# A change to a kernel

A Trainium2 kernel in raw Bass. Each change is traced through the code before it is run; then its result is given, and at the end why.

## The inputs

From the reference program:

~~~python
D_MODEL = 1024
BATCH = 1
SEQ = 256
DEPTH = 1
CHUNK = 64
PLE_DIM = 256
EPS = 1e-6
D_SGU = 1024
SGU_BLOCK = 128
SGU_HEADS = 8
SGU_HEAD_DIM = D_SGU // SGU_HEADS
D_CONV = 1024
CONV_WIDTH = 31
D_POOL = 1024
POOL_WINDOWS = (2, 4, 8, 16)
POOL_GROUPS = len(POOL_WINDOWS)
POOL_GROUP_DIM = D_POOL // POOL_GROUPS
N_BRANCH = 3
D_IN = 2 * D_SGU + 2 * D_CONV + D_POOL + N_BRANCH * D_MODEL
SPLITS = (2 * D_SGU, 2 * D_SGU + 2 * D_CONV, 2 * D_SGU + 2 * D_CONV + D_POOL)
D_FF = -(-8 * D_MODEL // (3 * 256)) * 256
DEPTH_2 = 2
N_MIXERS = 2
N_RET_LAYERS = (DEPTH_2 + 1) // 2
N_MLA_LAYERS = DEPTH_2 // 2
DN_ALPHA = (2.0 * DEPTH_2) ** 0.25
DN_BETA = (8.0 * DEPTH_2) ** -0.25
LN_EPS = 1e-5
ROPE_BASE = 10000.0
RET_HEADS = 4
RET_DK = D_MODEL // RET_HEADS
RET_DV = 2 * RET_DK
RET_HK = RET_HEADS * RET_DK
RET_HV = RET_HEADS * RET_DV
RET_IN = 2 * RET_HK + 2 * RET_HV
RET_CHUNK = 128
MLA_HEADS = 8
MLA_NOPE = 128
MLA_ROPE = 64
MLA_VDIM = 128
MLA_Q_RANK = 384
def setup_inputs(seed=0):
    out = dict(first_inputs(seed))
    for name, value in second_inputs(seed + 1).items():
        if name != "x":
            out[name + "_2"] = value
    return out
def setup_inputs(seed=0):
    import zlib
    import numpy as np
    out = dict(_drawn_inputs(seed))
    spreads = {}
    factors = {'g_sgu_v': 3.093,
     'b_sgu_v': 7.964,
     'b_dw': 3.241,
     'b_conv_ln': 7.104,
     'ret_gn_g_2': 8.0,
     'ret_gn_b_2': 8.0,
     'mla_q_norm_2': 8.0,
     'mla_kv_norm_2': 8.0,
     'peer_u_2': 2.939}
    for name, (base, spread) in spreads.items():
        noise = np.random.default_rng([zlib.crc32(name.encode()), seed]).standard_normal(out[name].shape)
        drawn = base * np.exp(spread * noise) if base else spread * noise
        out[name] = __import__('jax').numpy.asarray(drawn.astype(out[name].dtype))
    for name, factor in factors.items():
        out[name] = (out[name] * factor).astype(out[name].dtype)
    return out
~~~

## The kernel

This version passes the check below. Parts that the changes do not touch are left out, as marked.

~~~python
import math
from contextlib import ExitStack, contextmanager
import concourse.bass as bass
from concourse import mybir
FP32 = mybir.dt.float32
I32 = mybir.dt.int32
U32 = mybir.dt.uint32
ALU = mybir.AluOpType
ACT = mybir.ActivationFunctionType
AX = mybir.AxisListType
P = 128
D = 1024
S = 256
KT = D // P
# ... lines 15 to 18 left out
PAD = CONV - 1
# ... lines 20 to 27 left out
HEADS, TOPK, NKEYS = 8, 16, 128
EXPERTS = NKEYS * NKEYS
LOWEST = -3.0e38
RING = 8
# ... lines 32 to 46 left out
BANKS = 4
# ... lines 48 to 79 left out
class Chain:
# ... lines 81 to 87 left out
    def link(self, ins):
        self.n += 1
        ins.then_inc(self.sem, 1)
        self.eng.wait_ge(self.sem, self.n if self.i is None else self.n + self.i * self.per)
    def step(self, ins):
        self.n += 1
        ins.then_inc(self.sem, 1)
# ... lines 95 to 97 left out
    def link_alone(self, ins):
        self.link(ins)
        if self.i is not None:
            self.eng.sem_inc(self.plain, 1)
class Turns:
# ... lines 103 to 116 left out
    def bank(self):
        return self.banks[self.n % BANKS]
    def wait_full(self):
        self.wait(self.full[self.n % BANKS], self.n // BANKS + 1)
# ... lines 121 to 124 left out
    def wait_free(self):
        self.wait(self.free[self.n % BANKS], self.n // BANKS)
    def wait_stored(self, use):
        self.wait(self.free[use % BANKS], use // BANKS + 1)
    def release(self, ins):
        ins.then_inc(self.free[self.n % BANKS], 1)
        self.n += 1
    def filled(self, ins):
        ins.then_inc(self.full[self.n % BANKS], 1)
        self.n += 1
# ... lines 135 to 142 left out
def build(nc, stream, first_heads, ret_out_held, keys, cols, rows, x_cm, p_cm, sgu_wt, rcnt_in, positions, decay, uv0, uv1, out):
    ctx = ExitStack()
    with ctx:
# ... lines 146 to 156 left out
        X1 = sb("x1", [P, KT, S])
# ... lines 158 to 160 left out
        def region(tile, n, t=S, dt=None):
            a = AR[:, int(tile * S):int(tile * S) + n * t].rearrange("p (k t) -> p k t", t=t)
            return a if dt is None else a.bitcast(dt)
        RS, MU, QTM = (region(117 + j, 1)[:, 0, :] for j in range(3))
        PADH = region(0, KT, PAD + S)
# ... lines 166 to 168 left out
        PA = region(26, 2, ZPAD + S)
        PB = region(28.5, 2, ZPAD + S)
        POOLED = region(31, KT)
        POOLMIX = region(39, KT)
        U = region(47, KT)
        VT = region(55, TT, D)
        AIN = region(63, KT)
        GATES = [region(71 + KT * u, 2 * TT, 2 * S) for u in range(3)]
        SPLIT_X, SPLIT_C, SPLIT_P = (region(at, 4 * STEPS, P) for at in (63, 17, 95))
        BRANCHES = [region(at, 2 * TT, 2 * S) for at in (103, 39, 55)]
        MERGED = region(9, KT)
        RC = region(103, 4)
        SG = region(107, 4)
        WS = AR[:, 111 * S:115 * S].rearrange("p (h i) -> p h i", i=P)
        PT = region(115, 2)
        F = region(0, FT)
        MO = region(31, KT)
        PL = region(39, KT)
        SPLIT = region(47, 4 * STEPS, P)
        GA, GB, UA, UB = (AR[:, (63 + 2 * j) * S:(65 + 2 * j) * S] for j in range(4))
        FTM = region(71, TT, 2 * S)
        SPLIT_F = region(75, 2 * FT, P)
        FO = region(97, 2 * TT, 2 * S)
        QK = region(0, 16)
        V = region(16, TT, 2048)
        GTM = region(32, TT, 2048)
        SPLIT_R = region(48, 4 * STEPS, P)
        NORM_G = X0[:, :, :].rearrange("p k t -> p (k t)").rearrange("p (a d) -> p a d", d=D)
        NORM_B = RO
        DEC = region(80, 8)
        PR = region(88, 8)
        YN = region(64, 8, RET_DV)
        YG = region(48, 16)
        HELDW = AR[:, 0:2 * TILES * P].rearrange("p (b a n) -> p b a n", a=TILES, n=P)
        COS, SIN = region(97, 2), region(99, 2)
        RA, RB = region(101, 2), region(103, 2)
        DIFF = region(105, 2)
        DNEG = region(107, 2)
        POSF, ANG, TURN = (region(117 + j, 1) for j in range(3))
# ... lines 208 to 214 stand in the diff
        QR = region(82, 4)
        KN = region(26, KT)
        VM = region(34, TT, D)
        PS = region(64, 2 * MLA_HEADS)
        PTT = region(92, 8)
        OM = region(48, MLA_HEADS)
        KRM = region(86, 2)
        QP = region(88, 4)
        G = region(0, RING, 2 * D)
        SCO = region(64, 2 * HEADS * TT, NKEYS)
        QT = region(80, 2)
        RESIDENT_W = [region(at, TILES, P) for at in (72, 82, 90)]
        HTM = region(101, TT, D)
        MIX1 = region(56, 2, D)
        DG = region(109, RING, P)
        SK = region(113, 2, NKEYS)
        SL = region(114, 2, NKEYS)
        CA = region(115, 1)
        CB = region(116, 1)
        OH = region(117, 2)
        KEYS = SC[:, :, :].rearrange("p k t -> p (k t)").rearrange("p (j n) -> p j n", n=NKEYS)
        X1W = X1[:, :, :].rearrange("p k t -> p (k t)").rearrange("p (a b) -> p a b", b=P)
        IOTA16 = sb("iota16", [P, TOPK])
        IOTAI = sb("iota16_int", [P, TOPK], I32)
        M16 = sb("top_per_side", [P, 2, TOPK])
        I16 = sb("index_per_side", [P, 2, TOPK], U32)
        IF16 = sb("index_per_side_float", [P, 2, TOPK])
        T16 = sb("top_pairs", [P, TOPK])
        P16 = sb("place_of_pairs", [P, TOPK], U32)
        AB = sb("place_halves", [P, 2, TOPK], U32)
        ABF = sb("place_halves_float", [P, 2, TOPK])
        EI = sb("expert_halves", [P, 2, TOPK])
        EIDX = sb("expert_index", [P, 2, TOPK], I32)
        LAST_F = sb("last_expert", [P, 1])
        LAST_I = sb("last_expert_halves", [P, 2], I32)
        NM = sb("minus_top", [P, 1])
        EX = sb("exp_top", [P, 2, TOPK])
        ES = sb("exp_sum", [P, 2])
        GT = sb("gate", [P, 2, TOPK])
# ... lines 254 to 326 left out
        angles_ready, sines_ready = sem("angles_ready"), sem("sines_ready")
# ... lines 328 to 380 left out
        def _(pe):
# ... lines 382 to 384 left out
            def tile(i, width=1):
                b, at = divmod(t[0], TILES)
                first = at == 0
                if first:
                    if i is None:
                        pe.wait_ge(w_full[b % SLOTS], 16 * (b // SLOTS + 1))
                    else:
                        pe.wait_ge(w_full[b % SLOTS], 16 * (b // SLOTS + 1) + i * 16)
                t[0] += width
                w = WR[:, b % SLOTS, at:at + width, :]
                return w, ((b - 1) % SLOTS if first else None)
            def entered(ins, slot):
                if slot is not None:
                    ins.then_inc(w_free[slot], 1)
            def seven_step(unit, j, x, split, x_there=None, split_there=None, bank_there=None, aux_there=None, between=None):
                _, steps, w = SEVEN_UNITS[unit]
                step = SEVEN_STEP0[unit] + j
                b, slot = tile(None, w // 32)
# ... lines 403 to 414 left out
                for at, q in enumerate(order):
# ... lines 416 to 431 left out
                    if at == 0:
                        entered(last, slot)
# ... lines 434 to 454 left out
            def output_tile(x, kt, half, i=None, ready=None):
                for k in range(kt):
                    if ready:
                        ready(k)
                    w, slot = tile(i)
                    last = nc.tensor.matmul(ring.bank()[:, half * S:(half + 1) * S], w[:, 0, :], x[:, k, :],
                                            start=(k == 0), stop=(k == kt - 1))
                    entered(last, slot)
                return last
            def pairs(x, kt, tiles, halves_ready=None, i=None):
                for o in range(tiles):
                    if o % 2 == 0:
                        ring.wait_free()
                    last = output_tile(x, kt, o % 2, i, halves_ready if o == 0 else None)
                    if o % 2 or o == tiles - 1:
                        ring.filled(last)
            def token_major(x, kt, chunks, i=None):
                for _ in range(chunks):
# ... lines 473 to 478 left out
                    for k in range(kt):
                        w, slot = tile(i, 4)
                        w = w.rearrange("p a b -> p (a b)")
                        for tt, bank in enumerate((b0, b1)):
                            last = nc.tensor.matmul(bank[:, :], x[:, k, tt * P:(tt + 1) * P], w,
                                                    start=(k == 0), stop=(k == kt - 1))
                            if tt == 0:
                                entered(last, slot)
                                if k == kt - 1:
                                    ring.filled(last)
                    ring.filled(last)
# ... lines 490 to 495 left out
            def need_input():
                n["inp"] += 1
                pe.wait_ge(input_ready, n["inp"])
            def need_half(k):
                if k % (KT // 2) == 0:
                    need_input()
# ... lines 502 to 532 left out
            pairs(X1, KT, 8, need_half)
            pairs(X1, KT, 8)
            pairs(X1, KT, 8)
            pairs(X1, KT, 8)
            token_major(X1, KT, 2)
            pe.wait_ge(pooled_ready, 1)
            for g in range(4):
                pairs(POOLED[:, 2 * g:2 * g + 2, :], 2, 2)
# ... lines 541 to 545 left out
            for u in range(3):
                for j in range(STEPS):
                    seven_step(u, j, X1, SPLIT_X, sums_from(0) if u == 0 else None, None,
# ... lines 549 to 555 left out
            need_input()
# ... lines 557 to 611 left out
            for unit in range(FFN_UNITS):
                for j in range(STEPS):
                    seven_step(FFN_IN + unit, j, X1, SPLIT, (lambda j: pe.wait_ge(x_scaled, j + 1)) if unit == 0 else None,
# ... lines 615 to 626 left out
            pairs(PT, 2, 8)
# ... lines 628 to 633 left out
            pairs(X0, KT, 8, need_x)
# ... lines 635 to 638 left out
            loop(pairs, 2, X1, KT, 8, need_gated)
# ... lines 640 to 642 left out
            for u in range(2):
                for j in range(STEPS):
                    seven_step(RET_G + u, j, X1, SPLIT_R, None, 2 * STEPS + FT // 2 if u == 0 else None,
                               rotated_out if u == 0 and j == 0 else None)
            need_input()
# ... lines 648 to 656 left out
            for u in range(2):
                for j in range(STEPS):
                    seven_step(VALUES + u, j, X1, SPLIT_R, None, None, None,
# ... lines 660 to 673 left out
            def turn(e):
                pe.wait_ge(yn_ready, 2 * (e + 1))
                for c in range(4):
# ... lines 677 to 682 left out
                    if c % 2:
                        ring.filled(last)
# ... lines 685 to 695 left out
            def add_residual(c, tt, stop):
                for j in range(4):
                    last = nc.tensor.matmul(AUX[2 * tt + c][:, j * P:(j + 1) * P],
                                            X1[:, 4 * c + j, tt * P:(tt + 1) * P], ALPHA_I[:, :], start=False, stop=stop and j == 3)
# ... lines 700 to 730 left out
            def key_scores(head, tiles=(0, 1)):
# ... lines 732 to 738 left out
                ring.filled(last)
            def turn_tokens(tt, half, count, opens=False):
# ... lines 741 to 747 left out
                ring.filled(last)
            def early_weights(head):
                return QW[:, head, :, :] if head < 2 else X1W
            def first_queries(ready):
# ... lines 752 to 758 left out
                ring.filled(last)
            def early_step(head, tt, k):
# ... lines 761 to 765 left out
                if k == KT - 1:
                    ring.filled(last)
            def turn_queries():
# ... lines 769 to 772 left out
                ring.filled(last)
# ... lines 774 to 832 left out
            def weigh_slot(layer, tt, s, count, closes=False):
# ... lines 834 to 836 left out
                slot = s % RING
                for c in range(2):
                    last = nc.tensor.matmul(AUX[2 * tt + c][:, :], DG[:, slot, :],
                                            G[:, row(layer, slot), D + c * 512:D + (c + 1) * 512], start=False, stop=closes)
# ... lines 841 to 843 left out
            def query_step(layer, u, s):
                if s == 0:
                    ring.wait_free()
                if u < RESIDENT:
                    if s == 0:
                        pe.wait_ge(resident_loaded[u], 16 * (layer + 1))
                    w, slot = RESIDENT_W[u][:, s:s + 1, :], None
                else:
                    w, slot = tile(None)
# ... lines 853 to 855 left out
                entered(last, slot)
                if s == TOPK - 1:
                    ring.filled(last)
# ... lines 859 to 870 left out
                            ring.wait_stored(ring.n - 1)
                            key_scores(u + AHEAD - 1)
                        if u < HEADS - AHEAD:
                            two = 2 * (s - 2 * FIRST)
                            for k in range(3) if u and s == 2 else () if s < (2 if u else 2 * FIRST) else \
                                    (s,) if u else (two, two + 1):
                                query_step(layer, u, k)
                        else:
                            head = u - (HEADS - AHEAD)
                            if 3 <= s < 7:
                                early_step(head, 1, 2 * s - 6)
                                early_step(head, 1, 2 * s - 5)
                            elif s == 8:
                                turn_queries()
                            elif s == 10:
                                ring.wait_stored(ring.n - 1)
                                key_scores(head, (1,))
                with pe.Fori(0, HEADS - 1) as i:
                    for s in range(TOPK):
                        weigh_slot(layer, 1, s, base + HEADS * TOPK + s + 1 + i * TOPK)
                for s in range(TOPK):
                    weigh_slot(layer, 1, s, base + (UNITS - 1) * TOPK + s + 1, s == TOPK - 1)
                    if layer == 0 and s in (3, 6):
                        turn_output(0, s // 3 - 1)
            def turn_output(tt, half):
                pe.wait_ge(tokens_normed, 2 * tt + half + 1)
                ring.wait_free()
                for k in range(4):
                    at = (4 * half + k) * P
                    last = nc.tensor.transpose(ring.bank()[:, k * P:(k + 1) * P], HTM[:, tt, at:at + P], IDENT[:, :])
                ring.filled(last)
            among = peer(0, YG, 16, out0, [(1, 0), (1, 1)],
                         [(1, k) for k in range(2, 16)] + [(0, k) for k in range(8)])
            experts(0, among)
            turn_output(1, 0)
            turn_output(1, 1)
            ring.wait_stored(ring.n - 4)
            ring.wait_stored(ring.n - 3)
            def need_h(k):
                if k < KT // 2:
# ... lines 911 to 923 stand in the diff
            pe.wait_ge(packed_even, 16 * 4)
            pe.wait_ge(packed_odd, 16 * 4)
            stored_by_evacuation(8)
            out1 = t[0] // TILES
            def score(e):
                if e >= 2:
                    pe.wait_ge(mla_exp, 2 * (e - 1))
                for qt in range(TT):
                    o = AUX[e % 2][:, qt * S:(qt + 1) * S]
                    first = nc.tensor.matmul(o, QN[:, e, qt * P:(qt + 1) * P], KN[:, e, :], start=True, stop=False)
                    if e == 0 and qt == 0:
                        first.then_inc(w_free[(out1 - 1) % SLOTS], 1)
                    last = nc.tensor.matmul(o, QP[:, e // 2, qt * P:(qt + 1) * P], KRM[:, e % 2, :],
                                            start=False, stop=True)
                last.then_inc(mla_scored, 1)
            def turn_probs(e):
                pe.wait_ge(mla_prob, e + 1)
                if e >= 2:
                    pe.wait_ge(mla_probs_cm, e - 1)
                for kt in range(TT):
                    for qt in range(TT):
                        at = kt * S + qt * P
                        last = nc.tensor.transpose(AUX[2 + e % 2][:, at:at + P], PS[:, 2 * e + qt, kt * P:(kt + 1) * P],
                                                   IDENT[:, :])
                last.then_inc(mla_turned, 1)
            def weigh_values(e):
                pe.wait_ge(mla_probs_cm, e + 1)
                if e % 2 == 0:
                    ring.wait_free()
                for kt in range(TT):
                    last = nc.tensor.matmul(ring.bank()[:, (e % 2) * S:(e % 2 + 1) * S], VM[:, kt, e * P:(e + 1) * P],
                                            PTT[:, (2 * e + kt) % 8, :], start=(kt == 0), stop=(kt == 1))
                if e % 2:
                    ring.filled(last)
            for e in range(MLA_HEADS + 3):
                if e < MLA_HEADS:
                    score(e)
                if 0 <= e - 2 < MLA_HEADS:
                    turn_probs(e - 2)
                if e >= 3:
# ... lines 964 to 981 left out
        def _(pool):
# ... lines 983 to 1006 left out
            for j in range(STEPS):
                split(X1, SPLIT_X, j)
# ... lines 1009 to 1061 left out
            for layer in range(2):
# ... lines 1063 to 1068 left out
                def gather(s, columns, table, index, signal):
                    pool.indirect_dma_start(
                        G[:, row(layer, s % RING), columns], None, table, bass.IndirectOffsetOnAxis(ap=index, axis=0),
# ... lines 1072 to 1098 left out
        def _(act):
# ... lines 1100 to 1110 left out
            def evacuate(func, dst, scale=1.0):
                ring.wait_full_alone()
                ring.release(nc.scalar.activation(dst, halves(ring.bank()), func, scale=scale))
            def evacuate_tm(func, dst):
                ring.wait_full_alone()
                ring.release(nc.scalar.activation(dst, ring.bank()[:, :], func))
            def root(x, times=1):
                for _ in range(times):
                    n["roots"] += 1
                    act.wait_ge(var_ready, n["roots"])
                    nc.scalar.activation(x[:, :], x[:, :], ACT.Sqrt).then_inc(root_ready, 1)
# ... lines 1122 to 1139 left out
            root(RS)
# ... lines 1141 to 1146 left out
            for s in range(4):
                evacuate(ACT.Copy, PADZ[:, 2 * s:2 * s + 2, ZPAD:ZPAD + S])
# ... lines 1149 to 1153 left out
            for s in range(4):
                ring.wait_full()
                act.wait_ge(cols_loaded, 16)
                nc.scalar.activation(POOLMIX[:, 2 * s, :], ring.bank()[:, 0:S], ACT.Copy, scale=col("s_pool", 2 * s))
                ring.release(nc.scalar.activation(POOLMIX[:, 2 * s + 1, :], ring.bank()[:, S:2 * S], ACT.Copy,
                                                  scale=col("s_pool", 2 * s + 1)))
            def copy_first(unit):
                u1 = seven_results(unit)[0]
                act.wait_ge(product_ended, 5 * unit + 1)
                nc.scalar.activation(u1, SEVEN[1][:, 0:SEVEN_UNITS[unit][2]], ACT.Copy).then_inc(first_copied, 1)
# ... lines 1164 to 1172 left out
            root(RT)
            gates(1)
            root(RS)
            gain_bias(CV, CV, "g_conv_ln", "b_conv_ln", ACT.Silu)
            gates(2)
            root(RT)
            for u in range(3):
                copy_first(BRANCH + u)
            for k in range(4):
                act.wait_ge(merged_turned, k + 1)
                nc.scalar.activation(MERGED[:, 2 * k:2 * k + 2, :], halves(TURNED[k]), ACT.Copy)\
# ... lines 1184 to 1191 left out
            root(RF)
            for s in range(4):
                act.wait_ge(mix_added, s + 1)
                nc.scalar.activation(X1[:, 2 * s, :], X0[:, 2 * s, :], ACT.Copy, scale=col("g_ffn_pre", 2 * s))
                nc.scalar.activation(X1[:, 2 * s + 1, :], X0[:, 2 * s + 1, :], ACT.Copy,
# ... lines 1197 to 1199 left out
            root(RF)
            def store_f(unit, half):
                act.wait_ge(f_turned, 2 * unit + half + 1)
                k = 4 * unit + 2 * half
                nc.scalar.activation(F[:, k:k + 2, :], halves(AUX[3]), ACT.Copy).then_inc(f_stored, 1)
# ... lines 1205 to 1215 left out
            root(RF)
            act.dma_start(POSI[:, 0, :], positions.partition_broadcast(P)).then_inc(pos_loaded, 16)
            act.dma_start(DC[:, 0, :], decay.partition_broadcast(P)).then_inc(decay_loaded, 16)
            for s in range(4):
                evacuate(ACT.Copy, PL[:, 2 * s:2 * s + 2, :])
            for s in range(4):
# ... lines 1222 to 1224 left out
                ring.release(nc.scalar.activation(SG[:, 2 * (s % 2):2 * (s % 2) + 2, :], halves(ring.bank()), ACT.Sigmoid))
            for f in range(2):
                act.wait_ge(angles_ready, f + 1)
                nc.scalar.activation(SIN[:, f, :], SIN[:, f, :], ACT.Sin)
                nc.scalar.activation(COS[:, f, :], COS[:, f, :], ACT.Sin).then_inc(sines_ready, 1)
# ... lines 1230 to 1257 left out
            def store_head(e):
                for c in (2 * e, 2 * e + 1):
                    evacuate(ACT.Copy, YG[:, 2 * c:2 * c + 2, :])
# ... lines 1261 to 1263 left out
            root(RT, TT)
            root(RT, TT)
            store_head(0)
            root(RT, TT)
            store_head(1)
            root(RT, TT)
# ... lines 1270 to 1275 left out
            def peer(layer):
                def store_queries(head):
                    evacuate(ACT.Copy, QT[:, :, :])
                def store_early(head, tt):
                    ring.wait_full_alone()
                    ring.release(nc.scalar.activation(QTM, ring.bank()[:, 0:2 * P], ACT.Copy))
                def store_turned(head, tt):
                    ring.wait_full_alone()
                    ring.release(nc.scalar.activation(QT[:, :, tt * P:(tt + 1) * P],
                                                      ring.bank()[:, 0:2 * P].rearrange("p (c t) -> p c t", c=2), ACT.Copy))
                def store_tile_scores(head, tt):
                    ring.wait_full()
                    ring.release(nc.scalar.activation(
                        SCO[:, 2 * HEADS * tt + 2 * head:2 * HEADS * tt + 2 * head + 2, :],
                        ring.bank()[:, 0:2 * P].rearrange("p (c n) -> p c n", c=2), ACT.Copy))
                    ring.wait_stored(ring.n - 1)
                    act.sem_inc(head_scored, 1)
                def store_scores(head):
                    ring.wait_full()
                    ring.release(nc.scalar.activation(
                        SCO[:, :, :].rearrange("p (t u) n -> p t u n", t=TT)[:, :, 2 * head:2 * head + 2, :],
                        ring.bank()[:, :].rearrange("p (t u n) -> p t u n", t=TT, u=2), ACT.Copy))
                    ring.wait_stored(ring.n - 1)
                    act.sem_inc(head_scored, 1)
                def store_tokens(tt, half):
                    ring.wait_full_alone()
                    ring.release(nc.scalar.activation(X0[:, 4 * half:4 * half + 4, tt * P:(tt + 1) * P],
                                                      ring.bank()[:, :].rearrange("p (k t) -> p k t", k=4), ACT.Copy))
# ... lines 1304 to 1308 left out
                def slot_weights(unit, s, i):
                    par, slot = unit % 2, s % RING
                    step = lambda a, k: a if i is None else a + i * k
                    act.wait_ge(dots_ready, step(n0 + unit * TOPK + s + 1, 2 * TOPK))
                    link(nc.scalar.activation(DG[:, slot, :], IDENT[:, :], ACT.Gelu, scale=HD[:, slot:slot + 1]))
                    if s == 0:
                        act.wait_ge(gates_ready, step(units0 + unit + 1, 2))
                    nc.scalar.activation(DG[:, slot, :], DG[:, slot, :], ACT.Copy,
                                         scale=GT[:, par, s:s + 1]).then_inc(diag_ready, 1)
                root(RT)
# ... lines 1319 to 1325 left out
                ring.release(last)
# ... lines 1327 to 1339 left out
                root(RT)
# ... lines 1341 to 1361 left out
                                store_turned(head, 1)
                            elif s == 11:
                                store_tile_scores(head, 1)
                with repeat(act, HEADS // 2 - 1, (chain, 2 * TOPK)) as i:
                    for unit in (HEADS, HEADS + 1):
                        for s in range(TOPK):
                            slot_weights(unit, s, i)
                            if s == 0:
                                exps(1 - unit % 2, units0 + unit + 2, i)
                for unit in (UNITS - 2, UNITS - 1):
                    for s in range(TOPK):
                        slot_weights(unit, s, None)
                        if s == 0 and unit == UNITS - 2:
                            exps(1 - unit % 2, units0 + unit + 2, None)
                        if s == TOPK // 2 and unit == UNITS - 2:
                            root(RT)
                        if layer == 0 and unit == UNITS - 1 and s in (5, 8):
                            store_output(0, s // 3 - 1)
                root(RT)
                if layer == 0:
                    for head in range(2):
                        act.dma_start(QW[:, head, :, :], first_heads[EARLY + head]).then_inc(early_loaded, 16)
                    act.dma_start(RO[:, :, :], rows[7:9].partition_broadcast(P)).then_inc(rows_loaded, 16)
            def store_output(tt, half):
                ring.wait_full()
                for j in range(4):
                    k = 4 * half + j
                    last = nc.scalar.activation(X1[:, k, tt * P:(tt + 1) * P], ring.bank()[:, j * P:(j + 1) * P],
                                                ACT.Identity, bias=col("ffn_b0", k), scale=col("ffn_g0", k))
                    if tt and j < 3:
                        last.then_inc(h_ready_act, 1)
                ring.release(last)
                if tt:
                    ring.wait_stored(ring.n - 1)
                    act.sem_inc(h_ready_act, 1)
            peer(0)
            store_output(1, 0)
            ring.n += 1
            evacuate(ACT.Copy, CC[:, 0:2, :])
            evacuate(ACT.Copy, CC[:, 2:6:3, :])
# ... lines 1402 to 1413 stand in the diff
                evacuate(ACT.Copy, QN[:, 2 * s:2 * s + 2, :])
            for s in range(4):
                evacuate(ACT.Copy, KN[:, 2 * s:2 * s + 2, :])
                if s == 1:
                    act.wait_ge(rotated, 1)
                    for q in (1, 3):
                        for j in range(2):
                            at = 64 + j * 32
                            act.dma_start(QP[at:at + 32, q // 2:4:2, :], QR[q * 32:q * 32 + 32, 2 * j:2 * j + 2, :])\
                               .then_inc(packed_odd, 16)
            for c in range(2):
                for tt in range(TT):
                    evacuate_tm(ACT.Copy, VM[:, tt, c * 512:(c + 1) * 512])
            def probs_exp(e):
                act.wait_ge(mla_max, e + 1)
                for qt in range(TT):
                    nc.scalar.activation(PS[:, 2 * e + qt, :], AUX[e % 2][:, qt * S:(qt + 1) * S], ACT.Exp,
                                         bias=MX[:, e, qt:qt + 1], scale=MLA_SCALE,
                                         accum_out=SU[:, e, qt:qt + 1]).then_inc(mla_exp, 1)
            for e in range(MLA_HEADS + 3):
                if e < MLA_HEADS:
                    probs_exp(e)
                if 0 <= e - 2 < MLA_HEADS:
                    act.wait_ge(mla_turned, e - 1)
                    nc.scalar.activation(PTT[:, (2 * e - 4) % 8:(2 * e - 4) % 8 + 2, :], halves(AUX[2 + e % 2]), ACT.Copy)\
                      .then_inc(mla_probs_cm, 1)
                if e >= 3 and (e - 3) % 2:
                    evacuate(ACT.Copy, OM[:, e - 4:e - 2, :])
                if e == MLA_HEADS + 1:
                    act.dma_start(MIX1, rows[5:7].partition_broadcast(P)).then_inc(rows_loaded, 16)
                    load_resident(1, 0)
            load_resident(1, 1)
            load_resident(1, 2)
            peer(1)
        @block.vector
        def _(dve):
            chain = Chain(dve, dve_chain, waits_passed)
            link, link_alone = chain.link, chain.link_alone
            ring = Turns(dve, acc_full, acc_free, ACC)
            v = nc.vector
# ... lines 1454 to 1459 left out
            def rooted(dst, ins):
                n["roots"] += 1
                ins.then_inc(var_ready, 1)
                dve.wait_ge(root_ready, n["roots"])
                link(v.reciprocal(dst, dst))
            def rstd(half, width, eps):
                sums_done()
                rooted(RS[:, :], v.tensor_scalar(RS[:, :], AUX[3 - half][:, 0:S], 1.0 / width, eps,
                                                 ALU.mult, ALU.add))
            def rms_apply(dst, src, g, k0, k1, g0=0):
                for k in range(k0, k1):
                    last = v.scalar_tensor_tensor(dst[:, k, :], src[:, k, :], col(g, k - g0), RS[:, :], ALU.mult, ALU.mult)
# ... lines 1472 to 1482 left out
            def layer_scale(x, eps):
                rstd(0, D, eps)
                for k in (0, KT // 2):
                    half = x[:, k:k + KT // 2, :]
                    v.tensor_tensor(half, half, wide(RS, KT // 2), ALU.mult).then_inc(scaled, 1)
# ... lines 1488 to 1491 left out
            for k in (0, KT // 2):
                rms_apply(X1, X0, "g_mix_pre", k, k + KT // 2).then_inc(input_ready, 1)
# ... lines 1494 to 1543 left out
            with repeat(dve, 2, (ring, BANKS), (chain, 2 * CONV)) as i:
                for s in range(BANKS):
                    ring.wait_full()
                    dve.wait_ge(gate_half, s + 1 + i * BANKS)
                    ins = v.tensor_tensor(PADH[:, s + i * BANKS, PAD:PAD + S], ring.bank()[:, 0:S], SG[:, s, :], ALU.mult)
                    ring.release(ins)
# ... lines 1550 to 1633 left out
            def split_x(j):
                dve.wait_ge(x_scaled, j + 1)
                split(X1, SPLIT, j)
# ... lines 1637 to 1712 left out
            def angles(f):
# ... lines 1714 to 1721 left out
                link(v.tensor_scalar(SIN[:, f:f + 1, :], ANG, 3.1415925, -3.1415925, ALU.min, ALU.max))
                link(v.tensor_scalar(ANG, SIN[:, f:f + 1, :], -1.0, None, ALU.mult))
                link(v.tensor_tensor(ANG, ANG, SIN[:, f:f + 1, :], ALU.max))
                link(v.tensor_scalar(COS[:, f:f + 1, :], ANG, -1.0, math.pi / 2, ALU.mult, ALU.add))
# ... lines 1726 to 1728 left out
            for s in range(4):
# ... lines 1730 to 1735 left out
                link(v.tensor_tensor(X1[:, 2 * s:2 * s + 2, :], X0[:, 2 * s:2 * s + 2, :], t, ALU.add))
# ... lines 1737 to 1740 left out
            for j in range(STEPS):
                split(X1, SPLIT_R, j)
# ... lines 1743 to 1755 left out
            dve.wait_ge(sines_ready, 1)
            def rotate(src, f):
                cos, sin = (a[:, f, :][:, None, :].broadcast_to([P, 2, S]) for a in (COS, SIN))
                v.tensor_tensor(RA, src, cos, ALU.mult)
                return v.tensor_tensor(RB, src, sin, ALU.mult)
# ... lines 1761 to 1765 left out
            for s in range(2 * BANKS):
# ... lines 1767 to 1769 left out
                ring.release(rotate(halves(ring.bank()), 0))
                ring.wait_stored(ring.n - 1)
                v.tensor_tensor(QK[:, 2 * s:2 * s + 1, :], RA[:, 0:1, :], RB[:, 1:2, :], ALU.subtract)
                link(v.tensor_tensor(QK[:, 2 * s + 1:2 * s + 2, :], RB[:, 0:1, :], RA[:, 1:2, :], ALU.add))
# ... lines 1774 to 1830 left out
            def peer(layer):
# ... lines 1832 to 1975 left out
                def slot_dots(tt, unit, s, i):
                    slot, n = s % RING, n0 + unit * TOPK + s
                    landed = 16 * (n // RING + 1)
                    dve.wait_ge(gathered[slot], landed if i is None else landed + i * 16 * (2 * TOPK // RING))
                    v.scalar_tensor_tensor(G[:, row(layer, slot), 0:D], G[:, row(layer, slot), 0:D], 1.0, HTM[:, tt, :], ALU.mult, ALU.mult,
                                           accum_out=HD[:, slot:slot + 1]).then_inc(dots_ready, 1)
# ... lines 1982 to 2051 left out
                ring.release(last)
# ... lines 2053 to 2060 left out
                first_search()
                dve.wait_ge(head_scored, scored + 1)
                for p in range(CARRIED):
                    piece(p, 1, None)
                for s in range(FIRST):
                    slot_dots(0, 0, s, None)
                mixer_norm(1)
                dve.wait_ge(tokens_ready, 4 * layer + 4)
                pieces = [(p, 1) for p in range(CARRIED, PIECES)] + [(p, 2) for p in range(CARRIED)]
                for s in range(FIRST, TOPK):
                    slot_dots(0, 0, s, None)
                    two = 2 * (s - FIRST) if s < 2 * FIRST - 1 else 2 * (s - FIRST) - 2
                    for p, unit in () if s == 2 * FIRST - 1 else pieces[two:two + 2] if s < 10 else pieces[s:s + 1]:
                        if (p, unit) == (0, 2):
                            dve.wait_ge(head_scored, scored + 2)
                        piece(p, unit, None)
                unit_dots(0, 1, None)
                with repeat(dve, HEADS // 2 - 1, (chain, 2 * PIECE_STEPS)) as i:
                    for unit in (2, 3):
                        unit_dots(0, unit, i)
                dve.wait_ge(head_scored, scored + HEADS + 2)
                with repeat(dve, HEADS // 2 - 1, (chain, 2 * PIECE_STEPS)) as i:
                    for unit in (HEADS, HEADS + 1):
                        unit_dots(1, unit, i)
                unit_dots(1, UNITS - 2, None)
                for s in range(TOPK):
                    slot_dots(1, UNITS - 1, s, None)
                for p in range(6):
                    output_piece(p, 1)
                ring.n += 9 - 1 + 2 * (HEADS - EARLY) + 3 * EARLY
            peer(0)
            ring.n += 3
            ring.wait_full()
            for k in range(KT // 2, KT):
                j = k - KT // 2
                last = v.tensor_scalar(X1[:, k, P:2 * P], ring.bank()[:, j * P:(j + 1) * P], col("ffn_g0", k),
                                       col("ffn_b0", k), ALU.mult, ALU.add)
                if j < 3:
                    last.then_inc(h_ready_dve, 1)
            ring.release(last)
# ... lines 2101 to 2124 stand in the diff
            uq = ring.n
            ring.n += 6 + 4 + 4
            ring.wait_stored(uq + 4)
            ring.wait_stored(uq + 5)
            for half in range(2):
                rotate_mla(QR, (half, 2 + half), QN[:, 8 + half:11 + half:2, :])
            dve.sem_inc(rotated, 1)
            def probs_max(e):
                dve.wait_ge(mla_scored, e + 1)
                link(v.tensor_reduce(MX[:, e, :], halves(AUX[e % 2]), AX.X, ALU.max))
                v.tensor_scalar(MX[:, e, :], MX[:, e, :], -MLA_SCALE, None, ALU.mult).then_inc(mla_max, 1)
            def probs_norm(e):
                dve.wait_ge(mla_exp, 2 * (e + 1))
                link(v.reciprocal(SU[:, e, :], SU[:, e, :]))
                for qt in range(TT):
                    last = v.tensor_scalar(PS[:, 2 * e + qt, :], PS[:, 2 * e + qt, :], SU[:, e, qt:qt + 1], None, ALU.mult)
                last.then_inc(mla_prob, 1)
            probs_max(0)
            for e in range(MLA_HEADS):
                if e + 1 < MLA_HEADS:
                    probs_max(e + 1)
                probs_norm(e)
            ring.n += 4
            peer(1)
def _tiles(w, order):
    import numpy as np
    return [w[k * P:(k + 1) * P, n * P:(n + 1) * P] for k, n in order]
def _cm(n_tiles, kt):
    return [(k, n) for n in n_tiles for k in range(kt)]
def _tm(n_tiles, kt):
    return [(k, n) for c in range(0, len(n_tiles), 4) for k in range(kt) for n in n_tiles[c:c + 4]]
def _sevens(kt, first, second):
    return [(2 * j + k, n) for j in range(kt // 2) for k, cols in ((0, first), (0, second), (1, second), (1, first))
            for n in cols]
def _layout(inputs):
    import numpy as np
    f = lambda name: np.asarray(inputs[name])
    w_in = f("w_in")[0]
    t = []
    seq = range
    t += _tiles(w_in, _cm([n for j in seq(8) for n in (16 + j, 24 + j)], 8))
    t += _tiles(w_in, _cm(seq(32, 40), 8))
    t += _tiles(w_in, _cm(seq(0, 8), 8))
    t += _tiles(w_in, _tm(list(seq(8, 16)), 8))
    for g in range(4):
        t += _tiles(f("w_pool")[0, g], _cm(seq(2), 2))
    for g in (2, 1, 0):
        t += _tiles(w_in, _sevens(8, seq(40 + 8 * g, 44 + 8 * g), seq(44 + 8 * g, 48 + 8 * g)))
    for name in ("w_pool_out", "w_conv_out", "w_sgu_out"):
        t += _tiles(f(name)[0], _sevens(8, seq(4), seq(4, 8)))
    t += _tiles(f("w_out")[0], _sevens(8, seq(4), seq(4, 8)))
    for unit in seq(FFN_UNITS):
        n = seq(4 * unit, min(4 * unit + 4, FT))
        t += _tiles(f("w_ffn_in")[0], _sevens(8, n, [FT + a for a in n]))
    t += _tiles(f("w_ffn_out")[0], _sevens(FT, seq(4), seq(4, 8)))
    t += _tiles(f("w_ple")[0], _cm(seq(8), 2))
    t += _tiles(f("w_ple_gate")[0], _cm(seq(8), 8))
    ret = f("ret_w_in_2")[0]
    t += _tiles(ret, _cm(seq(0, 16), 8))
    for a in (32, 40, 16, 24):
        t += _tiles(ret, _sevens(8, seq(a, a + 4), seq(a + 4, a + 8)))
    ret_out = _tiles(f("ret_w_out_2")[0], _tm(list(seq(8)), 16))
    ret_out_held = np.empty((2, P, TILES, P), np.float32)
    for i, a in enumerate(ret_out[:2 * TILES]):
        ret_out_held[i // TILES, :, i % TILES, :] = a
    t += ret_out[2 * TILES:]
# ... lines 2191 to 2203 stand in the diff
    t += _tiles(f("mla_w_out_2")[0], _tm(list(seq(8)), 8))
    t += _tiles(f("peer_w_q_2")[1], _cm(seq(2 * (EARLY + RESIDENT), 16), 8))
    assert len(t) == BLOCKS * TILES, (len(t), BLOCKS * TILES)
    stream = np.empty((BLOCKS, P, TILES, P), np.float32)
    for i, a in enumerate(t):
        stream[i // TILES, :, i % TILES, :] = a
    first_heads = np.empty((2 * (EARLY + RESIDENT), P, TILES, P), np.float32)
    for i in range(2 * RESIDENT):
        layer, j = divmod(i, RESIDENT)
        at = 2 * (EARLY + j)
        for k, a in enumerate(_tiles(f("peer_w_q_2")[layer], _cm((at, at + 1), 8))):
            first_heads[2 * EARLY + i, :, k, :] = a
    for i in range(2 * EARLY):
        layer, head = divmod(i, EARLY)
        for j, a in enumerate(_tiles(f("peer_w_q_2")[layer], [(k, 2 * head + c) for k in seq(8) for c in seq(2)])):
            first_heads[i, :, j, :] = a
    def chan(a):
        return np.asarray(a).reshape(-1, P).T
    def freqs(d):
        return np.float32(10000.0) ** (-np.arange(0, d, 2, dtype=np.float32) / np.float32(d))
    cols = {
        "g_mix_pre": chan(f("g_mix_pre")[0]),
        "w_dw": f("w_dw")[0, :, 0, :].reshape(CONV, KT, P).transpose(2, 1, 0).reshape(P, -1),
        "b_dw": chan(f("b_dw")[0]), "g_conv_ln": chan(f("g_conv_ln")[0]), "b_conv_ln": chan(f("b_conv_ln")[0]),
        "s_pool": chan(f("s_pool")[0]), "g_mix_post": chan(f("g_mix_post")[0]),
        "g_ffn_pre": chan(f("g_ffn_pre")[0]), "g_ffn_post": chan(f("g_ffn_post")[0]),
        "q_norm": chan(f("mla_q_norm_2")[0]), "kv_norm": chan(f("mla_kv_norm_2")[0]),
        "ffn_g0": chan(f("ln_ffn_g_2")[0]), "ffn_b0": chan(f("ln_ffn_b_2")[0]),
        "freq_ret": freqs(RET_DK)[:, None], "freq_mla": np.tile(freqs(64), 4)[:, None],
        "sign": np.where(np.arange(P) % 64 < 32, -1.0, 1.0).astype(np.float32)[:, None],
        "half": (np.arange(P)[:, None] // 64 == np.arange(2)[None, :]).astype(np.float32),
        "mix_g": np.concatenate([chan(a) for a in f("ln_mix_g_2")], axis=1),
        "mix_b": np.concatenate([chan(a) for a in f("ln_mix_b_2")], axis=1),
    }
    cols = np.concatenate([cols[name] for name, _ in _COLS], axis=1)
    rows = np.stack([f("g_sgu_v")[0], f("b_sgu_v")[0], f("b_sgu_s")[0].reshape(-1), f("ln_mix_g_2")[0],
                     f("ln_mix_b_2")[0], f("ln_mix_g_2")[1], f("ln_mix_b_2")[1], f("ln_ffn_g_2")[1], f("ln_ffn_b_2")[1],
                     *f("ret_gn_g_2")[0].reshape(2, D), *f("ret_gn_b_2")[0].reshape(2, D)])
    def cm(a):
        return a.T.reshape(-1, P, S).transpose(1, 0, 2)
    t1 = np.arange(1, S + 1, dtype=np.float32)
    return {
# ... lines 2246 to 2248 left out
        "rcnt": np.stack([1.0 / np.minimum(t1, np.float32(w)) for w in WINDOWS]).astype(np.float32),
        "positions": f("positions_2")[0], "decay": f("ret_log1m_decay_2")[0].reshape(-1),
        "uv0": np.concatenate([f("peer_u_2")[0], f("peer_v_2")[0]], axis=1),
        "uv1": np.concatenate([f("peer_u_2")[1], f("peer_v_2")[1]], axis=1),
    }
def kernel(**inputs):
    import numpy as np
# ... lines 2256 to 2258 left out
    arrays = {k: np.ascontiguousarray(a) for k, a in _layout(inputs).items()}
    ap = {k: nc.dram_tensor(k, a.shape, mybir.dt.from_np(a.dtype), kind="ExternalInput").ap() for k, a in arrays.items()}
# ... lines 2261 to 2264 left out
~~~

## The check

Each version is built for the chip and then run in the instruction-level simulator with its race detector on. The run must end, and the outputs must be finite and agree with the reference within bounds. A version can fail by a data race, a semaphore race, a deadlock, NaN or inf, wrong values, a read of memory that it has not written, or a refusal by the build. The simulator fills memory that was never written with NaN and refuses most reads of bytes that still belong to an earlier tile. The race detector takes semaphore waits and drains, with what follows from them, as order. Queue order serves between TensorE's matmuls and transposes, except in the row-tile case below; on another engine it does not order a compute instruction's write after an earlier compute instruction's read, whatever the distance. It also counts as data races, when nothing orders them, two engines on one PSUM bank and 32-partition quadrant, reads included; two matmuls from different row tiles of one tiling mode into one bank and quadrant; and two Pool instructions in which different Q7 cores both read or both write the same 16 partitions, the cores being counted from each operand's start partition. A wait on an engine's compute instruction covers its earlier compute instructions. Most reads of SBUF or PSUM bytes last written under another tensor's name are refused, padding included.

## Change 1, to the kernel above

~~~diff
--- before.py
+++ after.py
@@ -208,7 +208,7 @@
         POSI = region(112, 1, dt=I32)
         DIFI = region(113, 2, dt=I32)
         DC = sb("decay_rates", [P, 5, 2 * RET_HEADS])
-        CC = region(0, 7)
+        CC = region(0, 6)
         CN = region(7, 5)
         KR = region(12, 1)
         QN = region(14, 12)
@@ -911,13 +911,18 @@
                     pe.wait_ge(h_ready_act, k + 1)
                 else:
                     pe.wait_ge(h_ready_dve, k - KT // 2 + 1)
-            pairs(X1, KT, 6, need_h)
+            pairs(X1, KT, 4, need_h)
+            ring.wait_free()
+            output_tile(X1, KT, 0)
             square_sums(kt=3)
-            pairs(X1, KT, 1)
+            ring.filled(output_tile(X1, KT, 1))
+            ring.wait_stored(ring.n - 2)
+            pairs(CC[:, 5:6, :], 1, 1)
+            need_input()
+            pairs(CN, 3, 2)
             square_sums(SC[:, 3:5, :], kt=2, half=1)
-            need_input()
-            pairs(CN, 3, 12)
-            t[0] += 4
+            pairs(CN, 3, 10)
+            t[0] += 11
             need_input()
             pairs(CN[:, 3:5, :], 2, 8)
             token_major(CN[:, 3:5, :], 2, 2)
@@ -1402,12 +1407,11 @@
             ring.wait_stored(ring.n - 2)
             ring.wait_stored(ring.n - 1)
             nc.scalar.activation(SC[:, 0:3, :], CC[:, 0:3, :], ACT.Square).then_inc(squares_ready, 1)
+            root(RS)
             evacuate(ACT.Copy, CC[:, 3:5, :])
             ring.wait_stored(ring.n - 1)
             nc.scalar.activation(SC[:, 3:5, :], CC[:, 3:5, :], ACT.Square).then_inc(squares_ready, 1)
-            root(RS)
-            ring.wait_full()
-            ring.release(nc.scalar.activation(CC[:, 6, :], ring.bank()[:, 0:S], ACT.Copy))
+            ring.n += 1
             root(RS)
             act.dma_start(KEYS, keys[1]).then_inc(keys_loaded, 16)
             for s in range(6):
@@ -2101,24 +2105,26 @@
             ring.wait_stored(ring.n - 1)
             dve.sem_inc(h_ready_dve, 1)
             c_uses = ring.n
-            ring.n += 4
+            ring.n += 3
             ring.wait_stored(c_uses)
             ring.wait_stored(c_uses + 1)
             rstd(0, 384, LN_EPS)
             link(rms_apply(CN, CC, "q_norm", 0, 3))
             dve.sem_inc(input_ready, 1)
+            dve.wait_ge(sines_ready, 2)
+            v.tensor_tensor(RA[:, 0, :], CC[:, 5, :], COS[:, 1, :], ALU.mult)
+            ring.wait_full()
+            ins = v.tensor_tensor(RB[:, 0, :], ring.bank()[:, 0:S], SIN[:, 1, :], ALU.mult)
+            ring.release(ins)
             ring.wait_stored(c_uses + 2)
             rstd(1, 256, LN_EPS)
             link(rms_apply(CN, CC, "kv_norm", 3, 5, 3))
             dve.sem_inc(input_ready, 1)
-            ring.wait_stored(c_uses + 3)
-            dve.wait_ge(sines_ready, 2)
             def rotate_mla(dst, k, src):
                 link(rotate(src, 1))
                 v.tensor_tensor(dst[:, k[0], :], RA[:, 0, :], RB[:, 1, :], ALU.subtract)
                 link(v.tensor_tensor(dst[:, k[1], :], RB[:, 0, :], RA[:, 1, :], ALU.add))
-            v.tensor_tensor(RA[:, 0, :], CC[:, 5, :], COS[:, 1, :], ALU.mult)
-            link(v.tensor_tensor(RB[:, 0, :], CC[:, 6, :], SIN[:, 1, :], ALU.mult))
+            ring.wait_stored(c_uses + 3)
             link(v.scalar_tensor_tensor(KR[:, 0, :], RB[:, 0, :], col("sign"), RA[:, 0, :], ALU.mult, ALU.add))
             for q in range(2):
                 v.tensor_scalar(KRM[:, q, :], KR[:, 0, :], col("half", q), None, ALU.mult)
@@ -2191,13 +2197,14 @@
     t += _tiles(f("peer_w_q_2")[0], _cm(seq(2 * (EARLY + RESIDENT), 16), 8))
     m = f("mla_w_in_2")[0]
     r1, r2 = m[:, 640:672], m[:, 672:704]
-    m = np.concatenate([m[:, :640]] + [r1, r2] * 2 + [r2, r1] * 2, axis=1)
-    t += _tiles(m, _cm((0, 1, 2, 5, 3, 4, 6), 8))
+    m = np.concatenate([m[:, :640]] + [r1, r2] * 2, axis=1)
+    t += _tiles(m, _cm((0, 1, 2, 5, 3, 4), 8))
+    t += [np.eye(P, dtype=np.float32)[np.arange(P) ^ 32]]
     uq = f("mla_w_uq_2")[0].reshape(384, MLA_HEADS, 192)
     uq = np.concatenate([uq[:, :, :128].reshape(384, -1), uq[:, :, 128:160].reshape(384, -1),
                          uq[:, :, 160:].reshape(384, -1)], axis=1)
     t += _tiles(uq, _cm(seq(12), 3))
-    t += [np.zeros((P, P), np.float32)] * 4
+    t += [np.zeros((P, P), np.float32)] * 11
     ukv = f("mla_w_ukv_2")[0]
     t += _tiles(ukv, _cm([2 * e for e in seq(8)], 2))
     t += _tiles(ukv, _tm([2 * e + 1 for e in seq(8)], 2))
~~~

### Trace

1. Hunks in the diff's order.
   - `CC = region(0, 6)`: was 7 tiles; drops `CC[:, 6]`.
   - PE: the first six projections become 4 tiles (two ring uses), one use filled by two `output_tile` calls with `square_sums(kt=3)` between, then `pairs(CC[:, 5:6, :], 1, 1)`; `need_input()` moves up; the 12 `CN` tiles split as 2 and 10; `t[0] += 11`.
   - ACT: first `root(RS)` moves before the `CC[:, 3:5]` evacuation; the `CC[:, 6]` copy becomes `ring.n += 1`.
   - DVE: `ring.n += 3`; the `RA` and `RB` products move earlier, `RB` now reading the ring bank and releasing it.
   - Host: tile 6 is replaced by one 128x128 permutation; padding goes from 4 to 11 tiles.

2. Ring counts, with c the first use. Before: 3+1+6. After: `pairs(X1, KT, 4)` gives c and c+1, the split pair gives c+2, the permutation c+3, then 1+5. Same total of 10. ACT covers c, c+1, c+2, skips c+3; DVE adds 3 and releases c+3. All three counters agree at c+4.

3. Stream counts. Host: 48+1+36+11 = 96, against 56+36+4 = 96. PE: 32+8+8+1+6+30 = 85, plus 11 is 96. A head holds 8*2 = 16 tiles in `first_heads[i, :, j, :]`, and `X1W` views 2048 columns as 16 tiles, so TILES is 16. The 11 skipped tiles are 85..95, inside the block 80..95, whose first tile is read at index 80. No block is missed.

4. Values of the permutation. `np.eye(P)[np.arange(P) ^ 32]` exchanges 32-row groups and is symmetric, so the transposed stationary operand makes no difference. `CC[:, 5]` holds r1,r2,r1,r2 from tile 5, and the product is r2,r1,r2,r1, which is what tile 6 held. `CC[:, 2:6:3]` still names 2 and 5. The values hold.

5. Does PE read `CC[:, 5]` too early? After `ring.filled(output_tile(X1, KT, 1))` n is c+3, so `ring.wait_stored(ring.n - 2)` waits for use c+1, the ACT instruction that wrote tiles 2 and 5. Ordered.

6. Does the moved root deadlock? ACT stops at `root(RS)` until DVE has sums. PE reaches `square_sums(kt=3)` after `output_tile(X1, KT, 0)`, needing only c, c+1 evacuated. DVE then gets its sums, ACT proceeds to c+2, and PE fills c+2 without awaiting ACT's root. Next, `pairs(CN, 3, 2)` is use c+4, needing c freed. Use c+7 needs c+3, freed by DVE before its second `rstd`. ACT's second root needs PE's second `square_sums`, which precedes the 10 tiles. No cycle.

7. DVE buffers. `RA` at 101 and `RB` at 103 overlap `HTM` (101..108). PE's transposes of `HTM` precede use c in PE order, and DVE has waited on c. DVE's own reads of `HTM` precede the completed `link(rms_apply(CN, CC, "q_norm", 0, 3))`. `RB` takes one PSUM input and one SBUF input, legal on VectorE. `KR` waits on `ring.wait_stored(c_uses + 3)`, which completes `RB` and the earlier `RA`. That closes without `link`.

8. Bank sharing. The third use writes half 0, then half 1 of one bank with `start=True`. The half 0 group has ended, and the Trainium skill's PSUM page says `first_mm` clears bits, not data. `square_sums` goes to `AUX`. ACT reads c+2 only after `filled`; DVE reads c+3 after `wait_full`. No collision.

9. Neighbours of the added matmul: which increments does it carry? In `output_tile` each matmul goes through `entered(last, slot)`, which does `ins.then_inc(w_free[slot], 1)` when the tile opens a block. `pairs` then calls `ring.filled(last)`, `ins.then_inc(self.full[...], 1)`. With kt = 1, first and last matmul are the same instruction.

10. Is the permutation tile the first of a block? It is tile 48 of the 96; 48 = 3*16. The start of the 96 is block aligned: the old padding of 4 completed 92 to 96, and `out1 = t[0] // TILES` with `w_free[(out1 - 1) % SLOTS]` assumes alignment 32 tiles later. So `at == 0`, `slot` is not None, and this matmul receives two `then_inc` calls on two semaphores.

11. Did any passing instruction carry two? Old `CN` tiles ending a use: 56+3o+2 for odd o: 61, 67, 73, 79, 85, 91, none a multiple of 16. With kt = 8 the last k lies at 7 mod 8; kt = 2 ends at odd places; `token_major` ends at 4 mod 8 or later, never 0 mod 16. New `CN` uses end at 54, 60, 66, 72, 78, 84, also clear.

12. The rest of the code takes pains over this: `store_scores` releases, waits, then does `act.sem_inc(head_scored, 1)`; `store_output` guards `then_inc` with `j < 3` because the last one is released; DVE does `link(...)` then `dve.sem_inc(input_ready, 1)`. The hang page's listing shows a matmul with one completion update, `$S[5]++@complete`. The Trainium skill does not state the limit as a number, so the refusal is inferred from this consistent shape.

13. Weighing: data, order, counts and values all close. The one new form is the permutation matmul carrying both the weight-slot release and the bank-full increment, on every schedule since it is fixed at build. The forecast is that the build refuses an instruction with two semaphore updates; if the builder accepts two, the version should pass.

Verdict before the run: the build refuses it (chance of passing: 30 in 100).

### Result

The version was refused by the build.

~~~text
AssertionError: I-2885: 2 semaphore updates (w_free1, acc_full2) on one instruction; bass accepts 1. The compiler would reject acc_full2. Put acc_full2 on a later instruction.
  line 380, in build: @block.tensor
  line 920, in _: pairs(CC[:, 5:6, :], 1, 1)
  line 470, in pairs: ring.filled(last)
  line 133, in filled: ins.then_inc(self.full[self.n % BANKS], 1)
~~~

## Trying a fix

Steps 9 and 10 found it: the lone matmul of `pairs(CC[:, 5:6, :], 1, 1)`, line 920, opens a block at tile 48, so `entered` puts `w_free1` on it and `ring.filled`, line 133, adds `acc_full2`. Two matmuls can share the two updates.

~~~diff
--- before.py
+++ after.py
@@ -918,5 +918,8 @@
             ring.filled(output_tile(X1, KT, 1))
             ring.wait_stored(ring.n - 2)
-            pairs(CC[:, 5:6, :], 1, 1)
+            ring.wait_free()
+            w, slot = tile(None)
+            entered(nc.tensor.matmul(ring.bank()[:, 0:P], w[:, 0, :], CC[:, 5, 0:P], start=True, stop=True), slot)
+            ring.filled(nc.tensor.matmul(ring.bank()[:, P:S], w[:, 0, :], CC[:, 5, P:S], start=True, stop=True))
             need_input()
             pairs(CN, 3, 2)
~~~

The first matmul frees the previous block's slot and the second, later in queue order, fills the bank, so each carries one update. Both use the same permutation tile and write disjoint columns, each a finished group. Stream and ring counts stay as traced. The risk left is a data or semaphore race in the moved DVE and ACT work, which the refusal could have hidden; the printed waits appear to cover it. Chance of passing: 80 in 100.

The patched version passed the check.

The passing run confirms that one update on each of the two matmuls satisfies the build, and that the race the forecast feared in the moved DVE and ACT work did not appear; the patched version was not run on a chip. The patch cures the fault. It gives up the single-instruction product for two matmuls on one tile. Moving the permutation off a block start, in the host list and in PE order, with the ring counts kept in step, would also keep the slot release off its matmul; that was not tried.

## Why change 1 failed

The rule comes from the message: "bass accepts 1" semaphore update on one instruction such as this matmul. Before the change, the seventh projection also began at tile 48 of this section, but it had kt = 8: the slot release fell on the matmul of k = 0 and the bank signal on that of k = 7.

On a chip. The build refuses this version, so no program exists and nothing reaches a chip.

The trace in hindsight. Steps 9 and 10 decided it, and the pair of semaphores in the message bears both out, the aligned start of the section included. Step 12 guessed the limit from the code's habits; the message settles it as 1.

Steps 6 and 8 lean on the left-out bodies of `square_sums` and `sums_done`. The patched version's pass in the simulator supports the order, bank and permutation arguments of steps 4 to 8, since it keeps the same design there; the failing version itself was not run.

To carry over. When a change shortens a matmul accumulation to one instruction, check whether helpers attach both a first-matmul and a last-matmul semaphore update to it, and compute whether its weight tile falls on a block boundary.
